# A change to a kernel

A Trainium2 kernel in Tile for eight cores. Each change is traced through the code before it is run; then its result is given, and at the end why.

## The inputs

From the reference program:

~~~python
D_MODEL = 2048
BATCH = 1
SEQ = 256
DEPTH = 2
CTX_LEN = 256
GRID_W = 64
D_MIX = D_MODEL
HEAD_DIM = 128
ATTN_W = D_MIX // 2
N_HEADS = ATTN_W // HEAD_DIM
N_KV_HEADS = 2
GQA_GROUP = N_HEADS // N_KV_HEADS
KV_W = N_KV_HEADS * HEAD_DIM
POOL_W = D_MIX // 4
POOL_WINDOWS = (2, 4, 8, 16)
POOL_GROUPS = len(POOL_WINDOWS)
POOL_GC = POOL_W // POOL_GROUPS
FOURIER_W = D_MIX - ATTN_W - POOL_W
FOURIER_GROUPS = 4
FOURIER_GC = FOURIER_W // FOURIER_GROUPS
OFF_Q = 0
OFF_K = OFF_Q + ATTN_W
OFF_V = OFF_K + KV_W
OFF_POOL = OFF_V + KV_W
OFF_FOURIER = OFF_POOL + POOL_W
OFF_GATE = OFF_FOURIER + FOURIER_W
IN_W = OFF_GATE + D_MIX
Q_BLOCK = 128
ROPE_THETA = 10000.0
AXIS_ROT = HEAD_DIM // 2
EPS = 1e-6
kernel_name = "hybrid_gqa_pool_fourier_prefix_dit"
_drawn_inputs = setup_float32
def setup_float32(seed: int = 0) -> dict:
    key = jax.random.key(0)
    ks = jax.random.split(key, 20)
    f32 = jnp.float32
    nrm = lambda k, shape: jax.random.normal(k, shape, f32)
    return {
        "x": nrm(ks[0], (BATCH, SEQ, D_MODEL)),
        "c": nrm(ks[1], (BATCH, D_MODEL)),
        "ctx": nrm(ks[2], (BATCH, CTX_LEN, D_MODEL)),
        "c_ctx": nrm(ks[3], (D_MODEL,)),
        "ada_w": nrm(ks[4], (DEPTH, D_MODEL, 3 * D_MODEL)) * (0.5 * D_MODEL ** -0.5),
        "ada_b": nrm(ks[5], (DEPTH, 3 * D_MODEL)) * 0.01,
        "norm_g": 1.0 + 0.02 * nrm(ks[6], (DEPTH, D_MODEL)),
        "w_in": nrm(ks[7], (DEPTH, D_MODEL, IN_W)) * (D_MODEL ** -0.5),
        "q_norm_g": 1.0 + 0.02 * nrm(ks[8], (DEPTH, HEAD_DIM)),
        "k_norm_g": 1.0 + 0.02 * nrm(ks[9], (DEPTH, HEAD_DIM)),
        "pool_w": nrm(ks[10], (DEPTH, POOL_GROUPS, POOL_GC, POOL_GC)) * (POOL_GC ** -0.5),
        "pool_scale": 1.0 + 0.02 * nrm(ks[11], (DEPTH, POOL_W)),
        "fourier_w": nrm(ks[12], (DEPTH, FOURIER_GROUPS, FOURIER_GC, FOURIER_GC)) * (FOURIER_GC ** -0.5),
        "w_out": nrm(ks[13], (DEPTH, D_MIX, D_MODEL)) * (D_MIX ** -0.5),
        "final_norm_g": 1.0 + 0.02 * nrm(ks[14], (D_MODEL,)),
    }
def setup_float32(seed=0):
    import zlib
    import numpy as np
    out = dict(_drawn_inputs(seed))
    spreads = {}
    factors = {'ctx': 5.366,
     'ada_b': 8.0,
     'norm_g': 8.0,
     'q_norm_g': 8.0,
     'k_norm_g': 8.0,
     'pool_scale': 8.0,
     'final_norm_g': 2.787}
    for name, (base, spread) in spreads.items():
        noise = np.random.default_rng([zlib.crc32(name.encode()), seed]).standard_normal(out[name].shape)
        drawn = base * np.exp(spread * noise) if base else spread * noise
        out[name] = __import__('jax').numpy.asarray(drawn.astype(out[name].dtype))
    for name, factor in factors.items():
        out[name] = (out[name] * factor).astype(out[name].dtype)
    return out
def setup_inputs():
    return {k: jnp.asarray(v).astype(jnp.bfloat16) for k, v in setup_float32(0).items()}
~~~

## The kernel

This version passes the check below.

~~~python
import math
import ml_dtypes
import numpy as np
import concourse.bass as bass
import concourse.tile as tile
from concourse import mybir
A = mybir.ActivationFunctionType
O = mybir.AluOpType
AX = mybir.AxisListType.X
F32 = mybir.dt.float32
BF = mybir.dt.bfloat16
EPS = 1e-6
SCALE = 128 ** -0.5
SYNC = mybir.DependencyInfo(mybir.DependencyClass.Sync, mybir.DependencyReason.DATA)
def input_shard_spec():
    every = ("core_a", "core_b", "hbm")
    return {"w_out": (None, None, every), "x": (None, None, every), "ctx": (None, None, every)}
def group_consts():
    out = np.zeros((8, 128, 1408), np.float32)
    n = np.arange(256)
    m = np.arange(128)
    for r in range(8):
        op1, op2 = np.zeros((256, 256)), np.zeros((256, 256))
        ca1, ca2, cb2 = (np.zeros((128, 128)) for _ in range(3))
        if r < 4:
            win = (2, 4, 8, 16)[r]
            lo = np.clip(n - win // 2, 0, 255)
            hi = np.clip(n + (win - win // 2) - 1, 0, 255)
            for t in range(256):
                op1[lo[t] : hi[t] + 1, t] = 1.0 / (hi[t] - lo[t] + 1)
                op1[t, t] -= 1.0
            ca1 = np.eye(128)
        else:
            ang = 2 * np.pi * (np.outer(n, n) % 256) / 256
            op1, op2 = np.cos(ang) / 16, np.sin(ang) / 16
            ang = 2 * np.pi * (np.outer(m, m) % 128) / 128
            ca2, cb2 = np.cos(ang) / math.sqrt(128), -np.sin(ang) / math.sqrt(128)
        ops = np.concatenate([op1, op2], 1)
        out[r, :, 0:512] = ops[:128]
        out[r, :, 512:1024] = ops[128:]
        out[r, :, 1024:1152] = ca1
        out[r, :, 1152:1280] = ca2
        out[r, :, 1280:1408] = cb2
    return out.astype(ml_dtypes.bfloat16)
def rope_consts():
    t = np.arange(256)
    inv = 10000.0 ** (-np.arange(0, 64, 2, dtype=np.float32) / 64)
    ang = np.stack([(t // 64)[:, None] * inv, (t % 64)[:, None] * inv], 1).astype(np.float32)
    out = np.stack([np.cos(ang), -np.sin(ang), np.sin(ang)]).reshape(3, 2, 128, 64).transpose(2, 0, 1, 3)
    return np.ascontiguousarray(out.reshape(128, 384), np.float32)
def kernel(tc, ins, outs):
    with tc.sbuf_pool(name="sb", bufs=1) as sb, tc.sbuf_pool(name="wk", bufs=2) as wk, tc.psum_pool(name="ps", bufs=1) as pp:
        with tc.manual_schedule():
            emit(tc, ins, outs, sb, wk, pp)
def emit(tc, ins, outs, sb, wk, pp):
    nc = tc.nc
    G = [list(range(8))]
    c_group = nc.inline_tensor(group_consts().reshape(8 * 128, 1408), name="c_group")
    c_rope = nc.inline_tensor(rope_consts(), name="c_rope")
    c_id = nc.inline_tensor(np.eye(128).astype(ml_dtypes.bfloat16), name="c_id")
    c_sel = nc.inline_tensor(np.array([[1.0, 0.0]] * 4 + [[0.0, 1.0]] * 4, np.float32).repeat(128, 0).reshape(1024, 2), name="c_sel")
    def T(name, shape, dt=BF, tag=None):
        return sb.tile(shape, dt, name=name, tag=tag or name)
    def W(tag, shape, dt=F32):
        return wk.tile(shape, dt, name=tag, tag=tag)
    def PB(i, shape, dt=F32):
        return pp.tile(shape, dt, name=f"b{i}", tag=f"b{i}")
    V, S, PE, PO = nc.vector, nc.scalar, nc.tensor, nc.gpsimd
    mm = PE.matmul
    x, ctx = ins["x"], ins["ctx"]
    w_in, ada_w = ins["w_in"], ins["ada_w"]
    src = [x[0], ctx[0]]
    xst = T("xst", [128, 8, 4], F32)
    hx0 = [T(f"hx0{s}", [128, 8, 2, 256], tag=f"hT{s}") for s in range(2)]
    kvall = {(0, s): T(f"kvall0{s}", [128, 8, 2, 64], tag=f"kvall{s}") for s in range(2)}
    mxg = {(0, s): T(f"mxg0{s}", [128, 8, 256], tag=f"mxg{s}") for s in range(2)}
    mxa = {(0, s): T(f"mxa0{s}", [128, 8, 256], tag=f"mxa{s}") for s in range(2)}
    hx1 = [T("hx10", [128, 8, 2, 256]), None]
    kvp = [T(f"kvp{s}", [128, 8, 128]) for s in range(2)]
    stall = [T(f"st{s}", [128, 8, 2], F32) for s in range(2)]
    kvall.update({(1, s): T(f"kvall1{s}", [128, 8, 2, 64]) for s in range(2)})
    mxg[1, 0] = T("mxg10", [128, 8, 256])
    mxa.update({(1, 0, m): T(f"mxa10{m}", [128, 8, 128]) for m in range(2)})
    fall = [T(f"fall{m}", [128, 8, 256]) for m in range(2)]
    fst = [T(f"fst{m}", [128, 8, 1], F32) for m in range(2)]
    shared = [*fall, *fst, xst, *hx0, *kvall.values(), *mxg.values(), *mxa.values(), hx1[0], *kvp, *stall]
    loads = []
    def load(dst, src_, depth=3):
        i = nc.sync.dma_start(out=dst, in_=src_)
        if len(loads) >= depth:
            tc.add_manual_dep(i.ins, loads[-depth].ins.name, SYNC, reason="queue depth")
        loads.append(i)
        return i
    def hold(j, i):
        tc.add_manual_dep(loads[j].ins, i.ins.name, SYNC, reason="behind an exchange")
    adw = [[None] * 3, [None] * 3]
    def load_ada(l, parts, step=4, ks=None, depth=3):
        for a in parts:
            if ks is None:
                adw[l][a] = T(f"adw{l}{a}", [128, 16, 256], tag=f"adw{a}")
        for k in ks or range(0, 16, step):
            for a in parts:
                load(
                    adw[l][a][:, k : k + step, :],
                    ada_w[l, k * 128 : (k + step) * 128, bass.ds(pid * 256 + a * 2048, 256)].rearrange("(k p) c -> p k c", p=128),
                    depth,
                )
    def load_win(l, dst, which, step, ks=None, depth=3):
        first = None
        for k in ks or range(0, 16, step):
            for d, n, off, mul in which:
                i = load(
                    dst[:, k : k + step, d : d + n],
                    w_in[l, k * 128 : (k + step) * 128, bass.ds(pid * mul + off, n)].rearrange("(k p) c -> p k c", p=128),
                    depth=depth,
                )
                first = first or i
        return first
    def load_wout(l, tag, depth=3, ks=range(0, 16, 4)):
        wout[l] = T(f"wout{l}", [128, 16, 256], tag=tag)
        for k in ks:
            load(wout[l][:, k : k + 4, :], ins["w_out"][l, k * 128 : (k + 4) * 128, :].rearrange("(k p) c -> p k c", p=128), depth)
    QUKV = [(0, 128, 0, 128), (128, 128, 1536, 128), (256, 64, 1024, 64)]
    GATES = [(0, 128, 2560, 128), (128, 128, 3584, 128)]
    wn = [T("wn0", [128, 16, 320]), T("wn1", [128, 16, 256])]
    wkv = T("wkv", [128, 2, 512])
    wg = [T("wg0", [128, 16, 256]), None]
    wout = [None, None]
    crow = T("crow", [32, 128])
    idb = T("idb", [128, 128])
    brow = T("brow", [1, 2, 3, 256])
    grow = T("grow", [1, 3, 256])
    rope = T("rope", [128, 3, 2, 2, 32], F32)
    xo = [T(f"xo{s}", [128, 2, 256]) for s in range(2)]
    PO.dma_start(out=rope[:].rearrange("p n m a c -> p (n m a c)"), in_=c_rope[:, :])
    S.dma_start(out=crow[0:16, :], in_=ins["c"].rearrange("b (k p) -> (b k) p", p=128))
    S.dma_start(out=xo[0][:], in_=src[0].rearrange("(m p) c -> p m c", p=128))
    S.dma_start(out=crow[16:32, :], in_=ins["c_ctx"].rearrange("(k p) -> k p", p=128))
    S.dma_start(out=idb[:], in_=c_id[:, :])
    S.dma_start(out=xo[1][:], in_=src[1].rearrange("(m p) c -> p m c", p=128))
    S.preload_act_table_set("natural_log_exp_and_others")
    ppid = nc.gpsimd.partition_id()
    vpid = nc.vector.partition_id()
    kpos = (vpid >> 1) & 2
    pid = nc.sync.partition_id()
    load_ada(0, (1, 0))
    hrow = T("hrow", [1, 4, 128])
    prow = T("prow", [1, 2, 128])
    sel = T("sel", [128, 2], F32)
    gcon = T("gcon", [128, 1408])
    pw = T("pw", [128, 2, 128])
    fw = T("fw", [128, 2, 128])
    PO.dma_start(out=grow[:, 0:2, :], in_=ins["norm_g"][:, bass.ds(ppid * 256, 256)].unsqueeze(0))
    PO.dma_start(out=brow[:], in_=ins["ada_b"].rearrange("l (a c) -> l a c", a=3)[:, :, bass.ds(ppid * 256, 256)].unsqueeze(0))
    load_win(0, wn[0], QUKV, 4, range(0, 8, 4), depth=4)
    eps = T("eps", [128, 1], F32)
    V.memset(eps[:], EPS)
    ones = T("ones", [128, 128])
    V.memset(ones[:], 1.0)
    wz = T("wz", [128, 512])
    V.memset(wz[:], 0.0)
    def warm(n, b):
        ps = PB(b, [128, 512])
        for _ in range(n):
            mm(ps[:], wz[:, 0:128], wz[:], start=True, stop=True)
    onef = T("onef", [128, 128], F32)
    V.memset(onef[:], 1.0)
    idf = T("idf", [128, 128], F32)
    def sigmoid_into(out, g):
        S.activation(out, g, A.Exp, scale=-1.0)
        S.activation(out, out, A.Ln, bias=1.0)
        S.activation(out, out, A.Exp, scale=-1.0)
    def rstd_into(out, ss, n):
        S.activation(out, ss, A.Ln, scale=1.0 / n, bias=eps[:])
        S.activation(out, out, A.Exp, scale=-0.5)
    st = {"n": 0}
    def gather(dst, mine, **how):
        sem = st["cc"].sems[st["n"]]
        st["n"] += 1
        inc = st["cc"].remote_dma_broadcast_einops(dst, mine, remote_sem=sem, **(how or {"repeat": "R p f -> S p R f"}))
        st["cc"].wait_inc(sem, inc, acquire=[dst])
    ss = T("ss", [128, 4], F32)
    cols = T("cols", [128, 8], F32)
    xT = [T(f"xT{s}", [128, 2, 256]) for s in range(2)]
    ps = PB(0, [128, 32], BF)
    PE.transpose(ps[:], crow[:], idb[0:32, 0:32])
    cgf = T("cgf", [128, 32], F32)
    cgc = T("cgc", [128, 32], F32)
    csg = T("csg", [128, 32], F32)
    scT = T("scT", [128, 16, 2])
    V.tensor_copy(cgf[:], ps[:])
    V.tensor_scalar(cgc[:], cgf[:], -40.0, None, O.max)
    V.tensor_copy(idf[:], idb[:])
    sigmoid_into(csg[:], cgc[:])
    V.tensor_tensor(scT[:], cgf[:].rearrange("p (s k) -> p k s", s=2), csg[:].rearrange("p (s k) -> p k s", s=2), O.mult)
    for s in range(2):
        for m in range(2):
            S.activation(W("nj2", [128, 256], BF)[:], xo[s][:, m], A.Square, accum_out=ss[:, 2 * s + m : 2 * s + m + 1])
    for s in range(2):
        ps = PB(2 + s, [128, 2, 256], BF)
        for t in range(2):
            for m in range(2):
                PE.transpose(ps[:, t, m * 128 : (m + 1) * 128], xo[s][:, m, t * 128 : (t + 1) * 128], idb[:])
        (V.tensor_copy if s == 0 else S.copy)(xT[s][:], ps[:])
    def ada(b, l, parts, ks, last=True, ps=None):
        if ps is None:
            ps = PB(b, [128, 3, 2, 2])
        for k in ks:
            for a in parts:
                for t in range(2):
                    mm(ps[:, a, t, :], adw[l][a][:, k, t * 128 : (t + 1) * 128], scT[:, k, :], start=(k == 0 and a == parts[0] and t == 0), stop=False, skip_group_check=True)
        if last:
            for i, a in enumerate(parts):
                for t in range(2):
                    mm(ps[:, a, t, :], brow[:, l, a, t * 128 : (t + 1) * 128], ones[0:1, 0:2], start=False, stop=(i == len(parts) - 1 and t == 1), skip_group_check=True)
        return ps
    ps = PB(0, [128, 8])
    for i in range(4):
        mm(ps[:, i : i + 1], grow[:, i // 2, (i % 2) * 128 : (i % 2 + 1) * 128], ones[0:1, 0:1], start=True, stop=True)
    V.tensor_copy(cols[:, 0:4], ps[:, 0:4])
    ada0 = ada(1, 0, (1, 0), range(0, 4), last=False)
    ab = {}
    def scale_cols(l, ps):
        for t in range(2):
            V.tensor_scalar(ab[l][:, t, 0:2], ps[:, 1, t, :], 1.0, cols[:, 2 * l + t : 2 * l + t + 1], O.add, O.mult)
    ab[0] = T("ab0", [128, 2, 4], F32)
    ab[1] = T("ab1", [128, 2, 4], F32)
    def row_bcast(b, colset, eng=V):
        ps = PB(b, [128, 256])
        for m in range(2):
            d = W("dg", [128, 128])
            if eng is V:
                V.tensor_scalar(d[:], idf[:], colset[m], None, O.mult)
            else:
                S.activation(d[:], idf[:], A.Copy, scale=colset[m])
            mm(ps[:, m * 128 : (m + 1) * 128], onef[:], d[:], start=True, stop=True)
        return ps
    hms = {}
    def h_slice(l, s, xr, dst, after=None):
        hm = T(f"hm{l}{s}", [128, 2, 256], tag=f"hm{s}")
        a = ab[l]
        i = V.tensor_scalar(hm[:, 0], xr[:, 0], a[:, 0, s : s + 1], a[:, 0, 2 + s : 3 + s], O.mult, O.add)
        if after is not None:
            tc.add_manual_dep(i.ins, after.ins.name, SYNC, reason="weights first")
        j = S.activation(hm[:, 1], xr[:, 1], A.Identity, scale=a[:, 1, s : s + 1], bias=a[:, 1, 2 + s : 3 + s])
        if dst is not None:
            gather(dst[:].rearrange("p r a c -> p r (a c)"), hm[:].rearrange("p a c -> p (a c)"))
        hms[l, s] = hm
        return j
    with tc.collective(replica_groups=G, shared_outs=[t[:] for t in shared], sems=len(shared)) as cc:
        st["cc"] = cc
        gather(xst[:], ss[:])
        PO.dma_start(out=hrow[:, 0:2, :], in_=ins["q_norm_g"][:, :].unsqueeze(0))
        PO.dma_start(out=hrow[:, 2:4, :], in_=ins["k_norm_g"][:, :].unsqueeze(0))
        PO.dma_start(out=grow[:, 2, :], in_=ins["final_norm_g"][bass.ds(ppid * 256, 256)].unsqueeze(0))
        PO.dma_start(out=prow[:], in_=ins["pool_scale"][:, bass.ds((ppid & 3) * 128, 128)].unsqueeze(0))
        PO.dma_start(out=sel[:], in_=c_sel[bass.ds(ppid * 128, 128), :])
        rs = T("rs", [128, 4], F32)
        V.reduce_sum(rs[:], xst[:].rearrange("p r i -> p i r"), axis=AX)
        rstd_into(rs[:], rs[:], 2048)
        xr0 = [T(f"xr0{s}", [128, 2, 256], F32, tag=f"xr{s}") for s in range(2)]
        ada(1, 0, (1, 0), range(4, 8), last=False, ps=ada0)
        def first_norm(s):
            ps = row_bcast(4 + s, [rs[:, 2 * s + m : 2 * s + m + 1] for m in range(2)])
            for t in range(2):
                V.tensor_tensor(xr0[s][:, t], xT[s][:, t], ps[:], O.mult)
        warm(1, 7)
        first_norm(0)
        ada(1, 0, (1, 0), range(8, 12), last=False, ps=ada0)
        ada(1, 0, (1, 0), range(12, 16), ps=ada0)
        scale_cols(0, ada0)
        V.tensor_copy(ab[0][:, :, 2:4], ada0[:, 0, :, :])
        i = h_slice(0, 0, xr0[0], hx0[0])
        j = len(loads)
        load_win(0, wn[0], QUKV[0:2], 4, range(8, 12, 4), depth=9)
        load_win(0, wn[0], QUKV[2:3], 8, range(8, 16, 8), depth=9)
        load_win(0, wn[0], QUKV[0:2], 4, range(12, 16, 4), depth=9)
        tc.add_manual_dep(loads[j].ins, i.ins.name, SYNC, reason="after the exchange")
        first_norm(1)
        i = h_slice(0, 1, xr0[1], hx0[1])
        hb = T("hb", [128, 4, 128], F32)
        ps = PB(0, [128, 4, 128])
        mm(ps[:].rearrange("p a c -> p (a c)"), ones[0:1, :], hrow[:].rearrange("p a c -> p (a c)"), start=True, stop=True)
        S.activation(hb[:, 0:2, :], ps[:, 0:2, :], A.Copy, scale=SCALE)
        S.copy(hb[:, 2:4, :], ps[:, 2:4, :])
        Ct = T("Ct", [128, 4, 2, 2, 2, 32], F32)
        St = T("St", [128, 4, 2, 2, 2, 32], F32)
        def tables(i):
            g = hb[:, i].rearrange("p (a h f) -> p a h f", a=2, h=2)
            for h in range(2):
                for m in range(2):
                    PO.tensor_tensor(Ct[:, i, m, :, h], rope[:, 0, m], g[:, :, h], O.mult)
                    PO.tensor_tensor(St[:, i, m, :, h], rope[:, 1 + h, m], g[:, :, 1 - h], O.mult)
        for i in (0, 2):
            tables(i)
        psc = T("psc", [128, 2], F32)
        pq = PB(1, [128, 2])
        for i in range(2):
            mm(pq[:, i : i + 1], prow[:, i, :], ones[0:1, 0:1], start=True, stop=True)
        V.tensor_scalar(psc[:], pq[:], sel[:, 0:1], sel[:, 1:2], O.mult, O.add)
        kvm = {}
        un = {}
        nat = {}
        qss = {}
        def nat_mm(l, s, m, ps, k, c0, c1, h):
            mm(ps[:, c0:c1], h, wn[l][:, k, c0:c1], start=k == 0, stop=k == 15)
        def kv_out(l, s, kv):
            kvm[l, s] = T(f"kvm{l}{s}", [128, 2, 64], tag=f"kvm{s}")
            for m in range(2):
                i = V.tensor_copy(kvm[l, s][:, m, :], kv[m])
            gather(kvall[l, s][:].rearrange("p r m c -> p r (m c)"), kvm[l, s][:].rearrange("p m c -> p (m c)"))
            return i
        def kv_part(s, b, engs):
            part = T(f"part{s}", [128, 8, 2, 64], tag="part")
            for m in range(2):
                ps = PB(b + m, [128, 512])
                for t in range(2):
                    mm(ps[:], hms[1, s][:, t, m * 128 : (m + 1) * 128], wkv[:, t, :], start=t == 0, stop=t == 1)
                i = (V.tensor_copy if engs[m] is V else S.copy)(part[:, :, m, :], ps[:].rearrange("p (r c) -> p r c", r=8))
            gather(kvp[s][:], part[:].rearrange("p r m c -> p r (m c)"), rearrange="R p S f -> S p R f")
            return i
        def kv_sum(s):
            kvm[1, s] = T(f"kvm1{s}", [128, 2, 64], tag=f"kvm{s}")
            with nc.allow_low_precision("eight partial sums, added in fp32"):
                i = V.reduce_sum(kvm[1, s][:].rearrange("p m c -> p (m c)"), kvp[s][:].rearrange("p r f -> p f r"), axis=AX)
            gather(kvall[1, s][:].rearrange("p r m c -> p r (m c)"), kvm[1, s][:].rearrange("p m c -> p (m c)"))
            return i
        def q_stat(l, s):
            qss[l, s] = T(f"qss{l}{s}", [128, 2], F32)
            for m in range(2):
                i = S.activation(W("nj", [128, 128], BF)[:], nat[l, s, m][:, 0:128], A.Square, accum_out=qss[l, s][:, m : m + 1])
            rstd_into(qss[l, s][:], qss[l, s][:], 128)
            return i
        def nat_u(l, s):
            un[l, s] = T(f"un{l}{s}", [128, 2, 128], tag=f"un{s}")
            for m in range(2):
                S.copy(un[l, s][:, m, :], nat[l, s, m][:, 128:256])
        def hv(l, s):
            h = (hx0 if l == 0 else hx1)[s]
            return lambda k: h[:, k // 2, k % 2, :]
        def nat_all(l, s, b, c0=0, c1=320, ks=range(16)):
            for m in range(2):
                if 0 in ks:
                    nat[l, s, m] = PB(b + m, [128, 320])
            for k in ks:
                for m in range(2):
                    nat_mm(l, s, m, nat[l, s, m], k, c0, c1, hv(l, s)(k)[:, m * 128 : (m + 1) * 128])
        def kv_ctx(l, b):
            ps = PB(b, [128, 2, 64])
            for m in range(2):
                for k in range(16):
                    mm(ps[:, m], hv(l, 1)(k)[:, m * 128 : (m + 1) * 128], wn[l][:, k, 256:320], start=k == 0, stop=k == 15)
            return ps
        def rope_tile(out, q, i, m, eng=V):
            p = "p" if eng is PO else "n"
            t1 = W(p + "t1", [128, 2, 2, 32])
            t2 = W(p + "t2", [128, 2, 2, 32])
            q4 = q.rearrange("p a (h f) -> p a h f", h=2)
            eng.tensor_tensor(t1[:].rearrange("p a h f -> p a (h f)"), q, Ct[:, i, m].rearrange("p a h f -> p a (h f)"), O.mult)
            for h in range(2):
                eng.tensor_tensor(t2[:, :, h], q4[:, :, 1 - h], St[:, i, m, :, h], O.mult)
            eng.tensor_tensor(out, t1[:].rearrange("p a h f -> p a (h f)"), t2[:].rearrange("p a h f -> p a (h f)"), O.add)
        qn, qT = {}, {}
        def q_norm(l, s, ms=range(2)):
            if 0 in ms:
                qn[l, s] = T(f"qn{l}{s}", [128, 2, 128], tag=f"qn{s}")
            for m in ms:
                r = qss[l, s][:, m : m + 1]
                q = nat[l, s, m][:, 0:128]
                if s == 0:
                    qr = W("qr", [128, 2, 64])
                    S.activation(qr[:].rearrange("p a c -> p (a c)"), q, A.Copy, scale=r)
                    rope_tile(qn[l, s][:, m], qr[:], l, m, PO)
                else:
                    V.scalar_tensor_tensor(qn[l, s][:, m], q, r, hb[:, l], O.mult, O.mult)
        def q_transpose(l, s, b):
            ps = PB(b, [128, 256], BF)
            for m in range(2):
                PE.transpose(ps[:, m * 128 : (m + 1) * 128], qn[l, s][:, m], idb[:])
            qT[l, s] = T(f"qT{l}{s}", [128, 256], tag=f"qT{s}")
            V.tensor_copy(qT[l, s][:], ps[:])
        kn, vs, kT = {}, {}, {}
        ksel = {}
        kss = T("kss", [128, 4], F32)
        kraw = {}
        def k_load(l, s):
            ksel[s] = ks = T(f"ks{l}{s}", [128, 2, 2, 64], tag=f"ks{s}")
            ksel["i"] = V.tensor_copy(ks[:].rearrange("p m r c -> p r m c"), kvall[l, s][:, bass.ds(kpos, 2), :, :])
            for m in range(2):
                S.activation(W("nj", [128, 128], BF)[:].rearrange("p (r c) -> p r c", r=2), ks[:, m], A.Square, accum_out=kss[:, 2 * s + m : 2 * s + m + 1])
        def v_load(l, s):
            vs[l, s] = T(f"vs{l}{s}", [128, 2, 2, 64], tag=f"vs{s}")
            V.tensor_copy(vs[l, s][:].rearrange("p m r c -> p r m c"), kvall[l, s][:, bass.ds(kpos + 4, 2), :, :])
        def k_rope(l, m, eng=V):
            kraw[m] = W("kr", [128, 128])
            rope_tile(kraw[m][:], ksel[0][:, m], 2 + l, m, eng)
        def k_norm(l):
            rstd_into(kss[:], kss[:], 128)
            for s in range(2):
                kn[l, s] = T(f"kn{l}{s}", [128, 2, 128], tag=f"kn{s}")
            for m in range(2):
                S.activation(kn[l, 0][:, m], kraw[m][:], A.Copy, scale=kss[:, m : m + 1])
            for m in range(2):
                V.scalar_tensor_tensor(kn[l, 1][:, m].rearrange("p (r c) -> p r c", r=2), ksel[1][:, m], kss[:, 2 + m : 3 + m], hb[:, 2 + l].rearrange("p (r c) -> p r c", r=2), O.mult, O.mult)
        def k_transpose(l, s, b):
            if s == 0:
                kT[l] = T(f"kT{l}", [128, 4, 128], tag="kT")
            ps = PB(b, [128, 2, 128], BF)
            for m in range(2):
                PE.transpose(ps[:, m], kn[l, s][:, m], idb[:])
            V.tensor_copy(kT[l][:, 2 * s : 2 * s + 2], ps[:])
        gps, gs, gc = {}, {}, {}
        def gate_mm(l, s, g, b, ks, h):
            if 0 in ks:
                gps[g] = PB(b, [128, 256])
            for k in ks:
                mm(gps[g][:], wg[l][:, k, g * 128 : (g + 1) * 128], h(k), start=k == 0, stop=k == 15)
        def gc_tile(g):
            gc[g] = W("gc", [128, 256])
            return gc[g]
        def gate_clip(l, s, g):
            if (l, s) not in gs:
                gs[l, s] = T(f"gs{l}{s}", [128, 2, 256], F32, tag=f"gs{s}")
            V.tensor_scalar(gc_tile(g)[:], gps[g][:], -40.0, None, O.max)
        def gate_sig(l, s, g):
            sigmoid_into(gs[l, s][:, g], gc[g][:])
        def gate_in(l, s, g):
            gate_clip(l, s, g)
            gate_sig(l, s, g)
        def gate_out(l, s, g):
            V.tensor_tensor(gs[l, s][:, g], gs[l, s][:, g], gc[g][:], O.mult)
        mixg, mixa, zt, zp = {}, {}, {}, {}
        def group_time(l, s, b):
            zp[l, s] = ps = PB(b, [128, 512])
            for m in range(2):
                mm(ps[:], un[l, s][:, m], gcon[:, m * 512 : (m + 1) * 512], start=m == 0, stop=m == 1)
        def group_z(l, s):
            zt[l, s] = W("z", [128, 512], BF)
            S.copy(zt[l, s][:], zp[l, s][:])
        def group_chan(l, s, b):
            ps = PB(b, [128, 256])
            for j in range(2):
                mm(ps[:], gw[:, l, j], zt[l, s][:, j * 256 : (j + 1) * 256], start=j == 0, stop=j == 1)
            return ps
        def group_out(l, s, ps):
            mixg[l, s] = T(f"mixg{l}{s}", [128, 256], tag=f"mixg{s}")
            i = V.scalar_tensor_tensor(mixg[l, s][:], ps[:], psc[:, l : l + 1], gs[l, s][:, 1], O.mult, O.mult)
            gather(mxg[l, s][:], mixg[l, s][:])
            return i
        sp, pt, pT = {}, {}, {}
        def scores(l, s, m, b):
            t0 = 0 if s == 0 else 2
            sp[s, m] = PB(b, [128, (4 - t0) * 128])
            mm(sp[s, m][:], qT[l, s][:, m * 128 : (m + 1) * 128], kT[l][:, t0:4].rearrange("p t c -> p (t c)"), start=True, stop=True)
        def soft(l, s, mid=None, mid1=None):
            n = 512 if s == 0 else 256
            nm, sm, ri = (T(f"{x}{l}{s}", [128, 2], F32) for x in ("nm", "sm", "ri"))
            for m in range(2):
                pt[s, m] = W("p", [128, 512], BF)[:, 0:n]
                V.reduce_max(nm[:, m : m + 1], sp[s, m][:], axis=AX, negate=True)
                S.activation(pt[s, m], sp[s, m][:], A.Exp, bias=nm[:, m : m + 1], accum_out=sm[:, m : m + 1])
            if mid:
                mid()
            for m in range(2):
                V.reciprocal(ri[:, m : m + 1], sm[:, m : m + 1])
                V.tensor_scalar(pt[s, m], pt[s, m], ri[:, m : m + 1], None, O.mult)
                if mid1 and m == 0:
                    mid1()
        def p_transpose(l, s, m, b):
            nt = 4 if s == 0 else 2
            ps = PB(b, [128, nt, 128], BF)
            for t in range(nt):
                PE.transpose(ps[:, t], pt[s, m][:, t * 128 : (t + 1) * 128], idb[:])
            pT[s, m] = W("pT", [128, 4, 128], BF)[:, 0:nt]
            V.tensor_copy(pT[s, m], ps[:])
        pvs = {}
        def pv(l, s, m, b):
            t0 = 0 if s == 0 else 2
            pvs[l, s, m] = ps = PB(b, [128, 128])
            for t in range(t0, 4):
                mm(ps[:], vs[l, t // 2][:, t % 2].rearrange("p r c -> p (r c)"), pT[s, m][:, t - t0], start=t == t0, stop=t == 3)
        def att_out(l, s, m):
            ps = pvs[l, s, m]
            c = slice(m * 128, (m + 1) * 128)
            if m == 0:
                mixa[l, s] = T(f"mixa{l}{s}", [128, 256], tag=f"mixa{s}")
            V.tensor_tensor(mixa[l, s][:, c], ps[:], gs[l, s][:, 0, c], O.mult)
            if l == 1:
                gather(mxa[l, s, m][:], mixa[l, s][:, c])
            elif m == 1:
                gather(mxa[l, s][:], mixa[l, s][:])
        x1T = {s: T(f"x1T{s}", [128, 2, 256], F32) for s in range(2)}
        wops = {}
        def wo_t(l, s, m, b, half, first):
            if first:
                wops[s, m] = PB(b, [128, 2, 128])
            ps = wops[s, m]
            for t in range(2):
                for k in range(8):
                    r = (mxg if half == 0 else mxa)[l, s][:, k, m * 128 : (m + 1) * 128]
                    mm(ps[:, t], wout[l][:, (1 - half) * 8 + k, t * 128 : (t + 1) * 128], r, start=first and t == 0 and k == 0, stop=not first and t == 1 and k == 7, skip_group_check=True)
        x1sq = {s: T(f"x1sq{s}", [128, 2, 256]) for s in range(2)}
        gt = {}
        def x1_out(s, m):
            c = slice(m * 128, (m + 1) * 128)
            for t in range(2):
                V.scalar_tensor_tensor(x1T[s][:, t, c], wops[s, m][:, t], gt[0][:, t, s : s + 1], xT[s][:, t, c], O.mult, O.add)
            return S.activation(x1sq[s][:, :, c], x1T[s][:, :, c], A.Square)
        def x1_stat(s, b):
            ps = PB(b, [128, 2])
            for m in range(2):
                for t in range(2):
                    mm(ps[:, m : m + 1], x1sq[s][:, t, m * 128 : (m + 1) * 128], ones[:, 0:1], start=t == 0, stop=t == 1)
            sm = T(f"smine{s}", [128, 2], F32)
            st["smine"] = V.tensor_copy(sm[:], ps[:])
            gather(stall[s][:], sm[:])
            return s, T(f"rstd1{s}", [128, 2], F32)
        def rstat(a):
            s, r = a
            V.reduce_sum(r[:], stall[s][:].rearrange("p r m -> p m r"), axis=AX)
            rstd_into(r[:], r[:], 2048)
        def x1_norm(s, r, b):
            ps = row_bcast(b, [r[:, m : m + 1] for m in range(2)])
            xr = T(f"xr1{s}", [128, 2, 256], F32, tag=f"xr{s}")
            for t in range(2):
                V.tensor_tensor(xr[:, t], x1T[s][:, t], ps[:], O.mult)
            return h_slice(1, s, xr, hx1[s])
        h0 = [hv(0, s) for s in range(2)]
        gw = T("gw", [128, 2, 2, 128])
        warm(6, 7)
        nat_all(0, 0, 6)
        kv_out(0, 0, [nat[0, 0, m][:, 256:320] for m in range(2)])
        qi = q_stat(0, 0)
        j = len(loads)
        load_win(0, wg[0], GATES[0:1], 4, range(0, 8, 4), depth=9)
        hold(j, qi)
        kvc = kv_ctx(0, 2)
        i = kv_out(0, 1, [kvc[:, m] for m in range(2)])
        j = len(loads)
        load_win(0, wg[0], GATES[0:1], 4, range(8, 16, 4), depth=4)
        hold(j, i)
        q_norm(0, 0)
        nat_u(0, 0)
        for i in (1, 3):
            tables(i)
        load(gcon[:], c_group[bass.ds(pid * 128, 128), :])
        load(pw[:], ins["pool_w"][:, bass.ds(pid & 3, 1), :, :].rearrange("l o c d -> c (l o) d"))
        load(fw[:], ins["fourier_w"][:, bass.ds(pid & 3, 1), :, :].rearrange("l o c d -> c (l o) d"))
        load_win(0, wg[0], GATES[1:2], 4, depth=4)
        load_wout(0, "wout0", 4)
        load_ada(0, (2,), depth=4)
        ja = len(loads)
        load_ada(1, (1, 0), ks=None, depth=4)
        k_load(0, 0)
        k_rope(0, 0)
        k_rope(0, 1)
        k_load(0, 1)
        v_load(0, 0)
        v_load(0, 1)
        k_norm(0)
        nat_all(0, 1, 0, 0, 256, ks=range(0, 8))
        gate_mm(0, 0, 0, 3, range(0, 8), h0[0])
        nat_all(0, 1, 0, 0, 256, ks=range(8, 12))
        q_transpose(0, 0, 5)
        k_transpose(0, 0, 4)
        k_transpose(0, 1, 5)
        gate_mm(0, 0, 0, 3, range(8, 10), h0[0])
        scores(0, 0, 0, 6)
        scores(0, 0, 1, 7)
        gate_mm(0, 0, 0, 3, range(10, 16), h0[0])
        gwp = PB(4, [128, 512])
        for l in range(2):
            mm(gwp[:, l * 256 : l * 256 + 128], gcon[:, 1024:1152], pw[:, l], start=True, stop=False)
            mm(gwp[:, l * 256 : l * 256 + 128], gcon[:, 1152:1280], fw[:, l], start=False, stop=True)
            mm(gwp[:, l * 256 + 128 : l * 256 + 256], gcon[:, 1280:1408], fw[:, l], start=True, stop=True)
        group_time(0, 0, 5)
        def mid0():
            gate_clip(0, 0, 0)
            gate_sig(0, 0, 0)
        soft(0, 0, mid0)
        nat_all(0, 1, 0, 0, 256, ks=range(12, 16))
        q_stat(0, 1)
        S.copy(gw[:].rearrange("p l j d -> p (l j d)"), gwp[:])
        group_z(0, 0)
        nat_u(0, 1)
        p_transpose(0, 0, 0, 6)
        p_transpose(0, 0, 1, 7)
        gate_mm(0, 0, 1, 2, range(0, 6), h0[0])
        gate_out(0, 0, 0)
        pv(0, 0, 0, 6)
        att_out(0, 0, 0)
        pv(0, 0, 1, 7)
        att_out(0, 0, 1)
        q_norm(0, 1)
        gate_mm(0, 0, 1, 2, range(6, 16), h0[0])
        gx = group_chan(0, 0, 4)
        gate_in(0, 0, 1)
        q_transpose(0, 1, 2)
        gate_mm(0, 1, 0, 3, range(0, 4), h0[1])
        scores(0, 1, 0, 6)
        scores(0, 1, 1, 7)
        gate_mm(0, 1, 0, 3, range(4, 16), h0[1])
        group_time(0, 1, 0)
        def mid1():
            gate_out(0, 0, 1)
            hold(ja, group_out(0, 0, gx))
        soft(0, 1, mid1)
        gate_in(0, 1, 0)
        group_z(0, 1)
        gate_mm(0, 1, 1, 2, range(8), h0[1])
        p_transpose(0, 1, 0, 4)
        p_transpose(0, 1, 1, 5)
        wo_t(0, 0, 0, 6, 1, True)
        pv(0, 1, 0, 4)
        pv(0, 1, 1, 5)
        wo_t(0, 0, 1, 7, 1, True)
        gate_out(0, 1, 0)
        att_out(0, 1, 0)
        att_out(0, 1, 1)
        gate_mm(0, 1, 1, 2, range(8, 16), h0[1])
        gx = group_chan(0, 1, 0)
        gate_in(0, 1, 1)
        wo_t(0, 0, 0, 6, 0, False)
        gt[0] = T("gt0", [128, 2, 2], F32)
        gp = ada(1, 0, (2,), range(16))
        wo_t(0, 0, 1, 7, 0, False)
        V.tensor_copy(gt[0][:], gp[:, 2, :, :])
        gate_out(0, 1, 1)
        group_out(0, 1, gx)
        x1_out(0, 0)
        x1_out(0, 1)
        ps = ada(2, 1, (1, 0), range(8), last=False)
        wo_t(0, 1, 0, 4, 1, True)
        r0 = x1_stat(0, 3)
        j = len(loads)
        load(wkv[:], w_in[1, bass.ds(pid * 256, 256), 1024:1536].rearrange("(t p) c -> p t c", p=128), 4)
        load_win(1, wn[1], QUKV[0:2], 4, range(0, 8, 4), depth=4)
        hold(j, st["smine"])
        ps = ada(2, 1, (1, 0), range(8, 12), last=False, ps=ps)
        wo_t(0, 1, 1, 5, 1, True)
        ps = ada(2, 1, (1, 0), range(12, 16), ps=ps)
        rstat(r0)
        V.tensor_copy(ab[1][:, :, 2:4], ps[:, 0, :, :])
        scale_cols(1, ps)
        wo_t(0, 1, 0, 4, 0, False)
        hx = x1_norm(0, r0[1], 3)
        x1_out(1, 0)
        wo_t(0, 1, 1, 5, 0, False)
        x1_out(1, 1)
        r1 = x1_stat(1, 0)
        j = len(loads)
        load_win(1, wn[1], QUKV[0:2], 4, range(8, 16, 4), depth=4)
        wg[1] = T("wg1", [128, 16, 256], tag="hT0")
        load_win(1, wg[1], GATES[1:2], 4, range(0, 8, 4), depth=4)
        hold(j, st["smine"])
        kv_part(0, 1, (S, S))
        x1n = T("x1n", [128, 2, 256], F32, tag="gs1")
        ps = PB(3, [128, 2, 256])
        for m in range(2):
            for t in range(2):
                PE.transpose(ps[:, m, t * 128 : (t + 1) * 128], x1T[0][:, t, m * 128 : (m + 1) * 128], idf[:])
        S.copy(x1n[:], ps[:])
        warm(3, 4)
        nat_all(1, 0, 6, 0, 256, ks=range(0, 2))
        rstat(r1)
        hc = x1_norm(1, r1[1], 5)
        nat_all(1, 0, 6, 0, 256, ks=range(2, 6))
        i = kv_part(1, 1, (V, S))
        fgB = T("fgB", [128, 256], F32, tag="xo1")
        fps = PB(4, [128, 256])
        mm(fps[:], ones[0:1, :], grow[:, 2, :], start=True, stop=True)
        S.copy(fgB[:], fps[:])
        kv_sum(0)
        j = len(loads)
        load_win(1, wg[1], GATES[1:2], 4, range(8, 16, 4), depth=4)
        hold(j, i)
        adw[1][2] = T("adw12", [128, 16, 256], tag="adw2")
        nat_all(1, 0, 6, 0, 256, ks=range(6, 16))
        q_stat(1, 0)
        i = kv_sum(1)
        j = len(loads)
        load_win(1, wg[1], GATES[0:1], 4, depth=4)
        hold(j, i)
        load_ada(1, (2,), ks=range(0, 16, 4), depth=4)
        load_wout(1, "hT1", 4, (8, 12, 0, 4))
        q_norm(1, 0)
        nat_u(1, 0)
        k_load(1, 0)
        k_rope(1, 0)
        k_load(1, 1)
        k_rope(1, 1)
        v_load(1, 0)
        v_load(1, 1)
        warm(4, 3)
        group_time(1, 0, 0)
        gate_mm(1, 0, 1, 2, range(8), hv(1, 0))
        k_norm(1)
        group_z(1, 0)
        gate_mm(1, 0, 1, 2, range(8, 16), hv(1, 0))
        gate_mm(1, 0, 0, 3, range(4), hv(1, 0))
        k_transpose(1, 0, 5)
        k_transpose(1, 1, 1)
        q_transpose(1, 0, 4)
        gate_clip(1, 0, 1)
        gate_sig(1, 0, 1)
        gate_mm(1, 0, 0, 3, range(4, 8), hv(1, 0))
        scores(1, 0, 0, 7)
        scores(1, 0, 1, 6)
        gx = group_chan(1, 0, 5)
        gate_mm(1, 0, 0, 3, range(8, 16), hv(1, 0))
        warm(3, 1)
        gt[1] = T("gt1", [128, 2, 2], F32)
        def mid2():
            gate_out(1, 0, 1)
            hold(-2, group_out(1, 0, gx))
            gate_clip(1, 0, 0)
            gate_sig(1, 0, 0)
        soft(1, 0, mid2)
        ops = {}
        def out_half(m, half, b=None):
            if half == 0:
                ops[m] = PB(b, [128, 256])
            for k in range(8):
                w = mxg[1, 0][:, k, m * 128 : (m + 1) * 128] if half == 0 else mxa[1, 0, m][:, k, :]
                mm(ops[m][:], w, wout[1][:, (1 - half) * 8 + k, :], start=half == 0 and k == 0, stop=half == 1 and k == 7)
        p_transpose(1, 0, 0, 7)
        gp = ada(0, 1, (2,), range(8), last=False)
        p_transpose(1, 0, 1, 6)
        ada(0, 1, (2,), range(8, 16), ps=gp)
        gate_out(1, 0, 0)
        pv(1, 0, 0, 7)
        att_out(1, 0, 0)
        pv(1, 0, 1, 6)
        att_out(1, 0, 1)
        S.copy(gt[1][:], gp[:, 2, :, :])
        gB = T("gB", [128, 256], F32, tag="xo0")
        out_half(0, 0, 5)
        gps1 = row_bcast(2, [gt[1][:, t, 0:1] for t in range(2)], S)
        S.copy(gB[:], gps1[:])
        for m in range(2):
            if m == 1:
                out_half(1, 0, 4)
            out_half(m, 1)
            y = W("y", [128, 256])
            V.tensor_tensor(y[:], ops[m][:], gB[:], O.mult)
            V.tensor_tensor(y[:], y[:], x1n[:, m], O.add)
            fs = T(f"fs{m}", [128, 1], F32)
            S.activation(W("nj2", [128, 256], BF)[:], y[:], A.Square, accum_out=fs[:])
            yg = T(f"yg{m}", [128, 256])
            V.tensor_tensor(yg[:], y[:], fgB[:], O.mult)
            gather(fst[m][:], fs[:])
            gather(fall[m][:], yg[:])
        for m in range(2):
            rf = T(f"rf{m}", [128, 1], F32)
            V.reduce_sum(rf[:], fst[m][:].rearrange("p r o -> p (r o)"), axis=AX)
            rstd_into(rf[:], rf[:], 2048)
            o = fall[m]
            V.tensor_scalar(o[:, 0:6], o[:, 0:6], rf[:], None, O.mult)
            S.activation(o[:, 6:8], o[:, 6:8], A.Copy, scale=rf[:])
            nc.sync.dma_start(out=outs[0][0, m * 128 : (m + 1) * 128, :], in_=o[:].rearrange("p r c -> p (r c)"))
~~~

## The check

Each version is built for the chip and then run in the instruction-level simulator with its race detector on. The run must end, and the outputs must be finite and agree with the reference within bounds. A version can fail by a data race, a semaphore race, a deadlock, NaN or inf, wrong values, a read of memory that it has not written, or a refusal by the build. The simulator fills memory that was never written with NaN and refuses most reads of bytes that still belong to an earlier tile. Tile gives a tile its slot at its first write; tiles of one tag take their slots in the order in which the code first writes them, while other ready work may be reordered; a deadlock over slots is found when the kernel is built.

## Change 1, to the kernel above

~~~diff
--- before.py
+++ after.py
@@ -669,7 +669,7 @@
         fgB = T("fgB", [128, 256], F32, tag="xo1")
         fps = PB(4, [128, 256])
         mm(fps[:], ones[0:1, :], grow[:, 2, :], start=True, stop=True)
-        S.copy(fgB[:], fps[:])
+        S.activation(fgB[:], fps[:], A.Copy, scale=2048**0.5)
         kv_sum(0)
         j = len(loads)
         load_win(1, wg[1], GATES[1:2], 4, range(8, 16, 4), depth=4)
@@ -737,6 +737,10 @@
         out_half(0, 0, 5)
         gps1 = row_bcast(2, [gt[1][:, t, 0:1] for t in range(2)], S)
         S.copy(gB[:], gps1[:])
+        rf = [T(f"rf{m}", [128, 1], F32) for m in range(2)]
+        def rf_in(m):
+            V.reduce_sum(rf[m][:], fst[m][:].rearrange("p r o -> p (r o)"), axis=AX)
+            PO.tensor_scalar(rf[m][:], rf[m][:], 2048 * EPS, -0.5, O.add, O.pow)
         for m in range(2):
             if m == 1:
                 out_half(1, 0, 4)
@@ -746,15 +750,19 @@
             V.tensor_tensor(y[:], y[:], x1n[:, m], O.add)
             fs = T(f"fs{m}", [128, 1], F32)
             S.activation(W("nj2", [128, 256], BF)[:], y[:], A.Square, accum_out=fs[:])
+            if m == 1:
+                rf_in(0)
             yg = T(f"yg{m}", [128, 256])
             V.tensor_tensor(yg[:], y[:], fgB[:], O.mult)
             gather(fst[m][:], fs[:])
             gather(fall[m][:], yg[:])
         for m in range(2):
-            rf = T(f"rf{m}", [128, 1], F32)
-            V.reduce_sum(rf[:], fst[m][:].rearrange("p r o -> p (r o)"), axis=AX)
-            rstd_into(rf[:], rf[:], 2048)
             o = fall[m]
-            V.tensor_scalar(o[:, 0:6], o[:, 0:6], rf[:], None, O.mult)
-            S.activation(o[:, 6:8], o[:, 6:8], A.Copy, scale=rf[:])
-            nc.sync.dma_start(out=outs[0][0, m * 128 : (m + 1) * 128, :], in_=o[:].rearrange("p r c -> p (r c)"))
+            if m == 1:
+                rf_in(1)
+            for i, (a, b) in enumerate(((0, 3), (3, 6))):
+                V.tensor_scalar(o[:, a:b], o[:, a:b], rf[m][:], None, O.mult)
+                if i == 0:
+                    S.activation(o[:, 6:8], o[:, 6:8], A.Copy, scale=rf[m][:])
+                e = 3 if i == 0 else 8
+                nc.sync.dma_start(out=outs[0][0, m * 128 : (m + 1) * 128, a * 256 : e * 256], in_=o[:, a:e].rearrange("p r c -> p (r c)"))
~~~

### Trace

**Step 1. The hunks.**
- Hunk 1: `S.copy(fgB[:], fps[:])` becomes `S.activation(fgB[:], fps[:], A.Copy, scale=2048**0.5)`. It touches bank tag `b4` and `fgB`, float32 [128, 256], tag `xo1`.
- Hunk 2: both `rf` tiles (names `rf0`, `rf1`, float32 [128, 1]) are made before the last loops. `rf_in(m)` does a VectorE sum of `fst[m]`, then a GpSimd add and power in place.
- Hunk 3: `rf_in(0)` is called in trip m = 1, between the Square into `fs` and the product `yg`.
- Hunk 4: `rstd_into` goes. `rf_in(1)` runs in the tail at m = 1. The scaling of `fall[m]` is cut into ranges 0:3, 3:6 and 6:8, and the output goes in two DMAs.

**Step 2. Is the arithmetic still the same norm?**
The old result is y · fg · (Σ/2048 + EPS)^-0.5, where `rstd_into(rf, rf, 2048)` computed the power as Ln and Exp. The new factor is (Σ + 2048·EPS)^-0.5, which equals 2048^-0.5 · (Σ/2048 + EPS)^-0.5. The missing 2048^0.5 = 45.25 comes from `scale=2048**0.5` on `fgB`. `fgB` has one reader, `V.tensor_tensor(yg[:], y[:], fgB[:], O.mult)`. The statistic `fs` is taken from `y`, before `fgB`, so Σ is not scaled. The product of the two constants is 1.

`yg` is bfloat16 and now about 45 times larger. A bfloat16 value keeps its relative precision under scaling, and an element of some thousands is far from overflow. Σ is a sum of squares plus 0.002048, so the power has a positive base and no NaN arises. The values agree.

**Step 3. Is the new ScalarE copy legal?**
The input is PSUM bank `b4`, float32, and the output is SBUF. The Trainium skill's page on ScalarE gives `func(scale * in + bias)` with immediates. `S.activation(hb[:, 0:2, :], ps[:, 0:2, :], A.Copy, scale=SCALE)` has the same operand kinds. The write to `fgB` stays the first write under tag `xo1`, at the same place in the code, so the slot order of that tag is untouched.

**Step 4. Who writes each `rf` byte before it is read?**
For m = 0, `V.reduce_sum(rf[m][:], fst[m][:]...)` writes all 128 × 1 elements, and `PO.tensor_scalar(rf[m][:], rf[m][:], ...)` reads and rewrites them. The readers are `V.tensor_scalar(o[:, a:b], ..., rf[m][:], ...)` and `S.activation(..., scale=rf[m][:])`, both later in the code. For m = 1, `rf_in(1)` precedes the same readers in the tail.

Inside `rf_in`, `m` is the argument and `rf` is the list. The comprehension's `m` does not leak. Before, the two tiles carried the same names and tags, so the space is unchanged. The chain VectorE to GpSimd to VectorE and ScalarE crosses engines, and no explicit wait is written. The accesses are to declared tiles, so the framework records the read-after-write edges and makes the semaphores; `manual_schedule` fixes order, and the other cross-engine read-after-write edges in the kernel rest on the same tracking.

**Step 5. Are the GpSimd operands legal?**
`rf` lies in SBUF, so the ban on GpSimd in PSUM does not apply. Dtypes are float32 in and out, and both scalars are immediates. The argument order (out, in, s1, s2, op0, op1) matches `V.tensor_scalar(ab[l][:, t, 0:2], ps[:, 1, t, :], 1.0, cols[...], O.add, O.mult)`, so the add comes first and the power second.

Does GpSimd accept `O.pow`? The Trainium skill does not say, and no other line of the kernel uses it. This remains an open risk of a build refusal or of an inaccurate result. Input and output are one identical access pattern, and each core serves its own 16 partitions, so no partition written by another core is read within the instruction.

**Step 6. Does `rf_in(0)` wait on `fst[0]` properly?**
`gather(fst[m][:], fs[:])` runs in trip m = 0, issues the broadcast on its own `sem` from `cc.sems`, and calls `wait_inc(sem, inc, acquire=[dst])`. The call `rf_in(0)` comes in trip m = 1, after that acquire. All eight columns are therefore in place for the sum over [128, 8]. For m = 1 the gather of `fst[1]` precedes `rf_in(1)` in the tail. No semaphore is added or shared: the order of gathers is still fst0, fall0, fst1, fall1, so `st["n"]` hands out the same ones.

**Step 7. Can the early wait close a cycle over cores?**
VectorE in trip 1 now does: y multiply, y add, the sum of `fst[0]` (needs all eight cores), then `yg1`. The send of `fall[1]` needs `yg1`. The send of `fst[0]` needs only `fs0`, from trip 0. Each core therefore sends `fst[0]` before its own wait, whatever the others do.

Which engine issues the broadcasts lies in unprinted code. If it is GpSimd, its order is fst0, fall0, power 0, fst1, fall1, power 1. Power 0 needs the local VectorE sum, which needs fst0 of all cores; each fst0 stands ahead of its core's power 0. If the acquire also stalled that queue, fst0 and fall0 depend only on trip 0 work, so they still arrive. `fst[1]` needs `fs1`, made by ScalarE from y, with no need for `rf`. No cycle forms.

**Step 8. The tail by hand.**
For m = 0, i = 0: VectorE scales o[:, 0:3], ScalarE scales o[:, 6:8], e = 3, and the DMA moves columns 0:768 from [128, 3·256]. For i = 1: VectorE scales o[:, 3:6], e = 8, and the DMA moves columns 768:2048 from [128, 5·256] = 1280. Both shapes match, and 768 + 1280 = 2048 covers the row without overlap. For m = 1 the rows are 128:256 and the ranges are the same.

Does the second DMA read unscaled blocks 6:8? ScalarE's scaling is written at i = 0, before that DMA in the code, so it is a tracked dependency, as is VectorE's on 3:6. The first DMA reads only 0:3, and the other writes touch 3:6 and 6:8, so no write hits bytes in flight.

Is `fall[0]` complete when it is scaled in place? Its acquire is in trip 0, over the whole tile, ahead of every reader. No broadcast writes `fall` again.

**Step 9. Removed work and neighbours.**
The two ScalarE instructions of `rstd_into` went, and nothing else read their result. `eps` keeps other readers. `Copy` is in every table set, so no table question arises. The loop names `a`, `b`, `e` and `i` reach no later code.

**Step 10. Weighing.**
Algebra, shapes, order over cores and dependencies close. The riskiest new access is GpSimd's in-place power on `rf`: its ordering closes with `PO.tensor_scalar(rf[m][:], rf[m][:], 2048 * EPS, -0.5, O.add, O.pow)` following the sum on the same tile. Only the acceptance of the power operation there is unproven. The forecast is that the version passes; a build refusal is the next likeliest end.

Verdict before the run: it passes the check (chance of passing: 86 in 100).

### Result

The version was refused by the build.

~~~text
AssertionError: tensor_scalar on nc.gpsimd: op0=add and op1=pow must each be one of bypass, add, subtract, mult, max, min, is_equal, is_gt, is_ge, is_le, is_lt, the Pool engine's TENSOR_SCALAR op set (neuron-cc: NCC_IXCG966 "Instruction engine check failed (Pool)"; a bit-vector op pair is a Vector-engine-only form there, NCC_IBIR766). not_equal and the bit-vector ops run on nc.vector.tensor_scalar; divide, pow, mod and abs_max on neither engine's tensor_scalar
~~~

## Trying a fix

Step 5 named this risk: whether GpSimd accepts `O.pow`. The message settles it for `op0=add and op1=pow` in `rf_in`: add is in the Pool set, pow is not, and VectorE's `tensor_scalar` lacks it too. ScalarE's Ln and Exp must supply the power.

~~~diff
--- before.py
+++ after.py
@@ -741,5 +741,7 @@
         def rf_in(m):
             V.reduce_sum(rf[m][:], fst[m][:].rearrange("p r o -> p (r o)"), axis=AX)
-            PO.tensor_scalar(rf[m][:], rf[m][:], 2048 * EPS, -0.5, O.add, O.pow)
+            V.tensor_scalar(rf[m][:], rf[m][:], 2048 * EPS, None, O.add)
+            S.activation(rf[m][:], rf[m][:], A.Ln)
+            S.activation(rf[m][:], rf[m][:], A.Exp, scale=-0.5)
         for m in range(2):
             if m == 1:
~~~

Exp(-0.5 · Ln(Σ + 2048·EPS)) is the intended power, so the 2048^0.5 in `fgB` still cancels. Add, Ln and Exp all have uses in the kernel. The added risk is ScalarE waiting in trip 1 on `fst[0]`, but its Square into `fs1` comes earlier and every core sends `fst[0]` from trip 0, so no cycle forms. A second fault hidden behind the refusal, in the split output, is the smaller remainder. Chance of passing: 90 in 100.

The patched version passed the check.

The run confirms that the build accepts the patched lines and the outputs agree with the reference; it did not run on a chip. The patch cures the fault. It gives up the power off ScalarE, which in trip 1 now waits on `fst[0]`, and moves the add to VectorE, though GpSimd's set has it. "ScalarE's Ln and Exp must supply the power" is too strong: `V.reciprocal` with a `Sqrt` activation is another route.

## Why change 1 failed

The rule that decides the case comes from the message: a GpSimd `tensor_scalar` takes both of its ops from a fixed set, and one op outside it is enough for a refusal. The refusal does not depend on data, shapes or order; `rf_in(0)` is the first call to make the instruction.

Before the change `rstd_into(rf[:], rf[:], 2048)` protected these lines, since it made the inverse root from Ln and Exp on ScalarE.

On a chip. The build refuses this version, so no program exists and nothing reaches a chip.

The trace in hindsight. Step 5 found the right line and asked the right question, "Does GpSimd accept `O.pow`?", but left it open, and step 10 still forecast a pass at 86. What was assumed is that a new op on a new engine would be accepted because the operands were legal in memory, dtype and argument order. Step 5's comparison with `V.tensor_scalar(..., O.add, O.mult)` showed only the order of arguments, on another engine and with another second op.

The printed code gave a warning: every other inverse root goes through `rstd_into`, `pow` occurs nowhere else, and the kernel's other GpSimd compute instructions are `tensor_tensor` with mult or add. That is a strong hint and not a proof, because the code does not print the list of allowed ops; it had to be known.

The algebra of step 2 and the column counts of step 8 recount correctly, and the patched version, which keeps both constants and the split output, passed. Two slips elsewhere did no harm. Step 1 counts four hunks where the diff has three, since its hunks 3 and 4 are one. Step 3 calls the write to `fgB` the first under tag `xo1`, but `xo[1]` is written under that tag earlier; it is only the first write of `fgB` itself, and its place in the order is unchanged.

To carry over. When a change gives an instruction an ALU op that the kernel does not already use in that instruction on that engine, check both ops of the instruction against that engine's op set before tracing order or arithmetic; on GpSimd `tensor_scalar`, pow is refused, and the message says VectorE's refuses it too.
